# Two-layer token mixer with attention, RWKV, GLA, dense and expert feed-forward

A Trainium2 kernel in raw Bass, and a series of changes to it. Each change is traced through the code, then its result is given.

The sync queue streams weight tiles into a ring of six slots. `mix_full` semaphores announce each fill by a mixer tile, and `tile_used` tells the queue when the Tensor engine is done with such a tile. In each of two layers the Tensor engine projects `hT` and runs the attention, RWKV and GLA branches through eight PSUM banks, while the Scalar and Vector engines evacuate the banks and do the elementwise work. `merge` gates and sums the three branches, and `layer_norm` closes each half of the layer. The channel mixer, dense in layer 0 and eight gated experts in layer 1, runs units of 256 columns in two alternating buffers and accumulates into banks 4 to 7. Semaphores order the engines, and the Vector engine orders its own dependent operations with `chained`, which waits on `dve_chain`, or by waiting on a semaphore that it raised itself.

## The inputs

The reference program's inputs, by name, type and shape:

~~~text
x_prompt: float32 [1, 128, 1024]
x_sample: float32 [1, 128, 1024]
cache_attn_k: float32 [1, 2, 128, 2, 64]
cache_attn_v: float32 [1, 2, 128, 2, 64]
state_rwkv: float32 [1, 2, 2, 4, 64, 64]
state_gla: float32 [1, 2, 2, 4, 32, 64]
c: float32 [1, 1024]
c_ctx: float32 [1024]
w_ada: float32 [2, 1024, 6144]
b_ada: float32 [2, 6144]
w_in: float32 [2, 1024, 5376]
attn_sink: float32 [2, 8]
rwkv_w0: float32 [2, 2, 256]
rwkv_w_a: float32 [2, 2, 1024, 64]
rwkv_w_b: float32 [2, 2, 64, 256]
rwkv_a0: float32 [2, 2, 256]
rwkv_a_a: float32 [2, 2, 1024, 64]
rwkv_a_b: float32 [2, 2, 64, 256]
rwkv_g_a: float32 [2, 1024, 128]
rwkv_g_b: float32 [2, 128, 256]
rwkv_k_k: float32 [2, 256]
rwkv_k_a: float32 [2, 256]
rwkv_r_k: float32 [2, 4, 64]
rwkv_ln_g: float32 [2, 256]
rwkv_ln_b: float32 [2, 256]
gla_gate_a: float32 [2, 2, 1024, 16]
gla_gate_b: float32 [2, 2, 16, 128]
gla_gate_bias: float32 [2, 2, 128]
gla_norm_g: float32 [2, 64]
w_up_a: float32 [2, 512, 1024]
w_up_b: float32 [2, 256, 1024]
w_up_c: float32 [2, 256, 1024]
w_out: float32 [2, 1024, 1024]
ln1_g: float32 [2, 1024]
ln1_b: float32 [2, 1024]
ln2_g: float32 [2, 1024]
ln2_b: float32 [2, 1024]
ffn_w_gate: float32 [1, 1024, 2816]
ffn_w_up: float32 [1, 1024, 2816]
ffn_w_down: float32 [1, 2816, 1024]
moe_router: float32 [1, 1024, 8]
moe_w_gate: float32 [1, 8, 1024, 3584]
moe_w_up: float32 [1, 8, 1024, 3584]
moe_w_down: float32 [1, 8, 3584, 1024]
~~~

## The kernel

This version passes the check below. Parts that the changes do not touch are left out, as marked.

~~~python
from contextlib import ExitStack
import numpy as np
import concourse.bass as bass
from concourse import mybir
ALU = mybir.AluOpType
ACT = mybir.ActivationFunctionType
AX = mybir.AxisListType
F32 = mybir.dt.float32
U32 = mybir.dt.uint32
P = 128
D = 1024
KC = D // P
TOK = 2 * P
L = 2
TW = 256
RING = 6
FF = 2816
FFE = 3584
NE = 8
DENSE_UNITS = FF // TW
EXPERT_UNITS = FFE // TW
MOE_UNITS = NE * EXPERT_UNITS
ADA_TILES = 6 * D // TW
LN_EPS = 1e-5
GN_EPS = 64e-5
ALPHA = (2.0 * L) ** 0.25
LEVELS = 6
SMALL = ["decay_rate", "gate_gla"]
FIRST = SMALL + ["q0", "q1", "kv", "br", "bk", "bv", "cqk", "cv", "cog"]
GATES = [f"gate{i}" for i in range(12)]
PROJ = FIRST + GATES
MIX = PROJ + ["up_a0", "up_a1", "up_b", "up_c"] + [f"out{i}" for i in range(4)]
MIX_DMAS = {"q0": 4, "q1": 4, "decay_rate": 4, "gate_gla": 3, "up_a0": 2, "up_a1": 2}
MIX_TILES = len(MIX)
CST = {}
def build_constants():
    t = np.arange(P)
    row, col = t[:, None], t[None, :]
    parts = []
    def add(name, a):
        CST[name] = (sum(x.shape[1] for x in parts), a.shape[1])
        parts.append(a.astype(np.float32))
    add("ident", row == col)
    add("ones", np.ones((P, P)))
    add("mean_d", np.full((P, P), 1.0 / D))
    add("blk", row // 64 == col // 64)
    add("blkm", (row // 64 == col // 64) / 64.0)
    decay = -np.exp(-0.5)
    le, lt, ge, gt = row <= col, row < col, row >= col, row > col
    first, second = row < 64, row >= 64
    for d, (inc, exc, cen) in enumerate([(le, lt, first), (ge, gt, second)]):
        add(f"tri{d}", np.concatenate([inc * 1.0 - cen, exc * 1.0 - cen], 1) * decay)
        add(f"trig{d}", (inc * 1.0 - cen) / 16.0)
        add(f"cen{d}", cen * decay)
        add(f"ceng{d}", cen / 16.0)
        add(f"mask{d}", np.concatenate([exc, exc, inc, inc], 1))
        pair = (row // 2 == col // 2) & (row != col)
        add(f"lv0T{d}", -1.0 * (exc & pair))
        add(f"lv0{d}", -1.0 * (exc.T & pair))
    for j in range(1, LEVELS + 1):
        add(f"lv{j}", (row // 2 ** (j + 1) == col // 2 ** (j + 1)) & (row // 2 ** j != col // 2 ** j))
    inv = (10000.0 ** (-np.arange(0, 32, 2, dtype=np.float32) / 32)).astype(np.float32)
    pos = np.stack([t // 64, t % 64]).astype(np.float32)
    dim = t % 64
    ang = (pos[dim // 32][:, :] * inv[dim % 16][:, None]).astype(np.float32)
    add("cos", np.cos(ang))
    add("sin", np.sin(ang))
    same = row // 32 == col // 32
    add("rot", 1.0 * (same & (row + 16 == col)) - 1.0 * (same & (row == col + 16)))
    add("hm64", (t[:, None] // 64 == np.arange(2)[None]))
    add("hm32", (t[:, None] // 32 == np.arange(4)[None]))
    add("iota8", np.broadcast_to(np.arange(8), (P, 8)))
    return np.concatenate(parts, 1)
NCST = build_constants().shape[1]
def build_program(nc, ins, outs):
    ctx = ExitStack()
    with ctx:
        def sb(name, shape, dt=F32):
            return ctx.enter_context(nc.sbuf_tensor(name, shape, dt))
        used_names = {}
        def sem(name):
            if name not in used_names:
                used_names[name] = ctx.enter_context(nc.semaphore(name))
            return used_names[name]
# ... lines 85 to 124 left out
        WORK, WIDE = 8832, 9600
# ... lines 126 to 132 left out
        bank = [ctx.enter_context(nc.psum_tensor(f"bank{i}", [P, 512], F32)) for i in range(8)]
        def C(name):
            a, n = CST[name]
            return cst[:, a:a + n]
        def shaped(v, shape):
            names = "abcd"[:len(shape)]
            if len(shape) < 2:
                return v
            return v.rearrange(f"p ({' '.join(names)}) -> p {' '.join(names)}",
                               **{k: n for k, n in zip(names[:-1], shape[:-1])})
        def carver(area, size, start=0):
            at = [start]
            def cut(*shape):
                a, n = at[0], int(np.prod(shape))
                assert a + n <= size, (a, n, size)
                at[0] = a + n
                return shaped(area[:, a:a + n], shape)
            return cut
        def bk(i, *shape):
            return shaped(bank[i][:, 0:int(np.prod(shape))], shape)
# ... lines 153 to 163 left out
        KR = [cut(2, 2, 2, P) for _ in range(2)]
        MTQ = [cut(2, 2, 2, P) for _ in range(2)]
        AKQ = [cut(2, 2, 2, P) for _ in range(2)]
# ... lines 167 to 176 left out
        glog, gtm = cut(512), cut(512)
        EG, EGn, Qh = cut(4, P), cut(4, P), cut(P)
        Qx, KcG, attT = cut(4, 4, P), cut(4, P), cut(4, 4, P)
        K2g, K2gn, s0gc, ecg = cut(2, P), cut(2, P), cut(2, 64), cut(2)
        oc, gsq = cut(512), cut(512)
# ... lines 182 to 185 left out
        hid, sgt = [cut(2, TOK) for _ in range(2)], [cut(2, TOK) for _ in range(2)]
        cut = carver(wide, WIDE)
        gateB, diag = cut(NE, TOK), cut(2, NE, P)
        cut = carver(small, 64)
        lg, top8, idxf, gts = cut(2, 8), cut(2, 8), cut(2, 8), cut(2, 8)
        block = ctx.enter_context(nc.Block())
        def w_tile(l, name):
            w_in = ins["w_in"][l].rearrange("(c p) n -> p c n", p=P)
            if name == "decay_rate":
                return [((slice(None), 64 * d + 128 * a, 64), ins[w][l, d].rearrange("(c p) n -> p c n", p=P))
                        for a, w in enumerate(["rwkv_w_a", "rwkv_a_a"]) for d in range(2)]
            if name == "gate_gla":
                return [((slice(None), 0, P), ins["rwkv_g_a"][l].rearrange("(c p) n -> p c n", p=P))] + [
                    ((slice(None), P + 16 * d, 16), ins["gla_gate_a"][l, d].rearrange("(c p) n -> p c n", p=P))
                    for d in range(2)]
            if name in ("q0", "q1"):
                h0 = 2 * int(name[1])
                return [((slice(None), P * jj + 64 * g, 64), w_in[:, :, 256 * g + 64 * (h0 + jj):256 * g + 64 * (h0 + jj) + 64])
                        for jj in range(2) for g in range(2)]
            t = PROJ.index(name) - len(SMALL)
            return [((slice(None), 0, TW), w_in[:, :, t * TW:(t + 1) * TW])]
        def slot8(s):
            return ring[:, s, :].rearrange("p (c n) -> p c n", c=KC)
        def slot2(s):
            return ring[:, s, :].rearrange("p (c n) -> p c n", c=2)
        fills = {}
        count = [0] * RING
        for l in range(L):
            for i, n in enumerate(MIX):
                count[i % RING] += 16 * MIX_DMAS.get(n, 1)
                fills[(l, n)] = (i % RING, count[i % RING])
        def tile_number(l, name):
            return MIX_TILES * l + MIX.index(name) + 1
        EVAC = {"decay_rate": "act", "gate_gla": "act", "q0": "dve", "q1": "dve", "kv": "dve", "br": "act",
                "bk": "dve", "bv": "act", "cqk": "dve", "cv": "act", "cog": "dve"}
# ... lines 221 to 225 left out
        EV_ACT, EV_DVE = n["act"], n["dve"]
        def evacuated(eng, l, name):
            who, k = evac_at[name]
            eng.wait_ge(sem(f"ev_{who}"), (EV_ACT if who == "act" else EV_DVE) * l + k)
        def dense_loop(eng, unit):
            for par in range(2):
                unit(0, par, par, par, True)
            with eng.Fori(1, DENSE_UNITS // 2) as i:
                for par in range(2):
                    unit(0, i * 2 + par, i * 2 + par, par)
            unit(0, DENSE_UNITS - 1, DENSE_UNITS - 1, 0)
        def moe_loop(eng, unit):
            for par in range(2):
                unit(0, par, par, par, True)
            with eng.Fori(1, EXPERT_UNITS // 2) as i:
                for par in range(2):
                    unit(0, i * 2 + par, i * 2 + par, par)
            with eng.Fori(1, NE) as e:
                with eng.Fori(0, EXPERT_UNITS // 2) as i:
                    for par in range(2):
                        unit(e, i * 2 + par, e * EXPERT_UNITS + i * 2 + par, par)
        @block.sync
        def _(sp):
            for name, dst in [("cT", cT), ("cst", cst), ("xT", xT), ("bada", bada), ("lnp", lnp), ("rv", rv),
                              ("w0row", w0row), ("glbrow", glbrow), ("sinkB", sinkB), ("router", router)]:
                sp.dma_start(dst[:], ins[name]).then_inc(sem("params_in"), 16)
            def layer_params(l):
                if l > 0:
                    sp.wait_ge(sem("gla_out"), l)
                for name, dst in [("wbB", wbB), ("abB", abB), ("gbw", gbw), ("glb", glb), ("s0r", s0r),
                                  ("s0g", s0g), ("kcT", kcT), ("vc", vc)]:
                    sp.dma_start(dst[:], ins[name][:, l]).then_inc(sem("layer_in"), 16)
            layer_params(0)
            ada = ins["w_ada"].rearrange("l (c p) n -> p l c n", p=P)
            turns = ADA_TILES // RING
            def ada_tile(l, i, s):
                sp.dma_start(slot8(s), ada[:, l, :, bass.ds(i * (RING * TW) + s * TW, TW)])\
                    .then_inc(sem(f"ada_full{s}"), 16)
            for s in range(RING):
                ada_tile(0, 0, s)
            for l in range(L):
                with sp.Fori(1 - l, turns) as i:
                    for s in range(RING):
                        sp.wait_ge(sem("ada_used"), i * RING + (l * ADA_TILES + s + 1 - RING))
                        ada_tile(l, i, s)
            def mixer_tiles(l):
                for i, name in enumerate(MIX):
                    s = i % RING
                    if i >= RING:
                        sp.wait_ge(sem("tile_used"), l * MIX_TILES + i - RING + 1)
                    elif l == 0:
                        sp.wait_ge(sem("ada_used"), L * ADA_TILES - RING + s + 1)
                    else:
                        sp.wait_ge(sem("dense_gu_used" if s % 3 < 2 else "dense_d_used"),
                                   DENSE_UNITS if s < 3 else DENSE_UNITS - 1)
                    full = sem(f"mix_full{s}")
                    if name in PROJ:
                        for (_, c0, cn), src in w_tile(l, name):
                            sp.dma_start(slot8(s)[:, :, c0:c0 + cn], src).then_inc(full, 16)
                    elif name.startswith("up_a"):
                        j0 = 2 * int(name[-1])
                        wa = ins["w_up_a"][l].rearrange("(g j d) n -> g d j n", g=2, j=4)
                        for g in range(2):
                            sp.dma_start(slot2(s)[64 * g:64 * g + 64], wa[g, :, j0:j0 + 2, :]).then_inc(full, 16)
                    else:
                        if name in ("up_b", "up_c"):
                            w = ins["w_" + name][l]
                        else:
                            w = ins["w_out"][l][int(name[-1]) * 256:int(name[-1]) * 256 + 256, :]
                        sp.dma_start(slot2(s), w.rearrange("(c p) n -> p c n", p=P)).then_inc(full, 16)
            def unit_loads(kind, u, par, gate, up, down):
                for k, src in enumerate([gate, up, down]):
                    s = 3 * par + k
                    if u is None:
                        last = max(i for i in range(MIX_TILES) if i % RING == s)
                        sp.wait_ge(sem("tile_used"), (MIX_TILES if kind == "moe" else 0) + last + 1)
                    elif k != 1:
                        sp.wait_ge(sem(f"{kind}_{'gu' if k == 0 else 'd'}_used"), u - 1)
                    sp.dma_start(slot8(s) if k < 2 else slot2(s), src).then_inc(sem(f"{kind}_full{s}"), 16)
            mixer_tiles(0)
            dg = ins["ffn_w_gate"][0].rearrange("(c p) n -> p c n", p=P)
            du = ins["ffn_w_up"][0].rearrange("(c p) n -> p c n", p=P)
            dd = ins["ffn_w_down"][0].rearrange("(u c p) n -> p u c n", p=P, c=2)
            def dense_unit(e, r, u, par, first=False):
                cols = bass.ds(u * TW, TW)
                unit_loads("dense", None if first else u, par, dg[:, :, cols], du[:, :, cols],
                           dd[:, bass.ds(u, 1)].rearrange("p u c n -> p (u c) n"))
            dense_loop(sp, dense_unit)
# ... lines 314 to 318 left out
            def moe_unit(e, r, u, par, first=False):
                cols = bass.ds(r * TW, TW)
                unit_loads("moe", None if first else u, par,
                           mg[:, bass.ds(e, 1), :, cols].rearrange("p e c n -> p (e c) n"),
                           mu[:, bass.ds(e, 1), :, cols].rearrange("p e c n -> p (e c) n"),
                           md[:, bass.ds(u, 1)].rearrange("p u c n -> p (u c) n"))
            moe_loop(sp, moe_unit)
            sp.wait_ge(sem("y_ready"), 1)
            sp.dma_start(outs["yT"], xT[:]).then_inc(sem("stored"), 16)
            sp.wait_ge(sem("stored"), 16)
        @block.gpsimd
        def _(pool):
# ... lines 331 to 346 left out
        def _(pe):
            mm = nc.tensor.matmul
            ident = C("ident")
            def acc(out, pairs, **kw):
                for n, (a, b) in enumerate(pairs):
                    last = mm(out, a, b, start=(n == 0), stop=(n == len(pairs) - 1), **kw)
                return last
            pe.wait_ge(sem("silu_c"), 1)
            for l in range(L):
                with pe.Fori(0, ADA_TILES // RING) as i:
                    for s in range(RING):
                        pe.wait_ge(sem(f"ada_full{s}"), i * 16 + 16 + l * 16 * (ADA_TILES // RING))
                        for h in range(2):
                            out = bank[l][:, bass.ds(i * (4 * RING) + (4 * s + 2 * h), 2)]
                            last = acc(out, [(slot8(s)[:, c, P * h:P * h + P], cS[:, c, :]) for c in range(KC)])
                        last.then_inc(sem("ada_used"), 1)
            def project(l, names):
                if names is FIRST:
                    pe.wait_ge(sem("h_ready"), 2 * l + 1)
                for name in names:
                    i = PROJ.index(name)
# ... lines 368 to 384 left out
                    else:
                        for h in range(2):
                            last = acc(b[:, h, :], [(w[:, c, P * h:P * h + P], hT[:, c, :]) for c in range(KC)])
                    last.then_inc(sem("tile_used"), 1)
            def attention(l):
                evacuated(pe, l, "kv")
# ... lines 391 to 530 left out
            def rwkv_norm(l):
                mm(bank[2][:, :], C("blkm"), yT[:, :, :], start=True, stop=True).then_inc(sem("gn_mean"), 1)
                pe.wait_ge(sem("gn_sq"), l + 1)
                mm(bank[3][:, :], C("blkm"), rtmp, start=True, stop=True).then_inc(sem("gn_var"), 1)
# ... lines 535 to 573 left out
            def rows_outer(l, tiles, src, first_bank):
                n = 0
                for name in tiles:
                    s, full = fills[(l, name)]
                    pe.wait_ge(sem(f"mix_full{s}"), full)
                    for c in range(2):
                        for m in range(KC):
                            last = mm(bk(first_bank + m // 2, 2, TOK)[:, m % 2, :], slot2(s)[:, c, P * m:P * m + P],
                                      src[:, n, :], start=(n == 0 and m % 2 == 0),
                                      stop=(n == 2 * len(tiles) - 1), skip_group_check=True)
                        n += 1
                    last.then_inc(sem("tile_used"), 1)
            def merge(l):
                evacuated(pe, l, "gate11")
                evacuated(pe, l, "gate10")
                pe.wait_ge(sem("gla_out"), l + 1)
                rows_outer(l, ["up_a0", "up_a1"], oaT, 0)
                rows_outer(l, ["up_b"], obT, 4)
                pe.wait_ge(sem("up_read"), 3 * l + 1)
                rows_outer(l, ["up_c"], ocT, 0)
                pe.wait_ge(sem("up_read"), 3 * l + 3)
                rows_outer(l, [f"out{i}" for i in range(4)], merged, 4)
            def layer_norm(n):
                pe.wait_ge(sem("ln_y"), n + 1)
                acc(bank[0][:, 0:TOK], [(C("mean_d"), yLN[:, m, :]) for m in range(KC)]).then_inc(sem("ln_mean"), 1)
                pe.wait_ge(sem("ln_sq"), n + 1)
                acc(bank[1][:, 0:TOK], [(C("mean_d"), mtmp[:, m, :]) for m in range(KC)]).then_inc(sem("ln_var"), 1)
            def gate_up(kind, par, k):
                pe.wait_ge(sem(f"{kind}_full{3 * par}"), k * 16)
                for h in range(2):
                    acc(bk(2 * par, 2, TOK)[:, h, :], [(slot8(3 * par)[:, c, P * h:P * h + P], hT[:, c, :])
                                                       for c in range(KC)])
                pe.wait_ge(sem(f"{kind}_full{3 * par + 1}"), k * 16)
                for h in range(2):
                    last = acc(bk(2 * par + 1, 2, TOK)[:, h, :], [(slot8(3 * par + 1)[:, c, P * h:P * h + P], hT[:, c, :])
                                                                  for c in range(KC)])
                last.then_inc(sem(f"{kind}_gu_used"), 1)
            def down(kind, par, k, hid_count):
                pe.wait_ge(sem(f"{kind}_full{3 * par + 2}"), k * 16)
                pe.wait_ge(sem(f"{kind}_hid"), hid_count)
                for c in range(2):
                    for m in range(KC):
                        last = mm(bk(4 + m // 2, 2, TOK)[:, m % 2, :], slot2(3 * par + 2)[:, c, P * m:P * m + P],
                                  hid[par][:, c, :], start=False, stop=False, skip_group_check=True)
                last.then_inc(sem(f"{kind}_d_used"), 1)
            def channel_mixer(l):
                pe.wait_ge(sem("h_ready"), 2 * l + 2)
                kind, units = ("dense", DENSE_UNITS) if l == 0 else ("moe", MOE_UNITS)
                if l == 1:
                    for st in range(2):
                        last = acc(bank[st][:, 0:NE], [(hT[:, c, P * st:P * st + P], router[:, c, :])
                                                       for c in range(KC)])
                    last.then_inc(sem("logits_done"), 1)
                    pe.wait_ge(sem("diag_ready"), 1)
                    for st in range(2):
                        for q in range(2):
                            last = mm(bank[4 + 2 * st + q][:, :], C("ones"), diag[:, st, 4 * q:4 * q + 4, :],
                                      start=True, stop=True)
                    last.then_inc(sem("gates_done"), 1)
                    pe.wait_ge(sem("gateB_ready"), 1)
                for b in range(4):
                    mm(bank[4 + b][:, :], zeros[:, 0:P], zeros[:, :], start=True, stop=False,
                       skip_group_check=True)
                gate_up(kind, 0, 1)
                def turn(i):
                    for par in (1, 0):
                        if par == 0 or not isinstance(i, int):
                            pe.wait_ge(sem(f"{kind}_hid"), i * 2 + (0 if par else 1))
                        gate_up(kind, par, i + (1 if par else 2))
                        down(kind, 1 - par, i + 1, i * 2 + (1 if par else 2))
                turn(0)
                with pe.Fori(1, (units - 1) // 2) as i:
                    turn(i)
                if units % 2 == 0:
                    pe.wait_ge(sem(f"{kind}_hid"), units - 2)
                    gate_up(kind, 1, units // 2)
                    down(kind, 0, units // 2, units - 1)
                    down(kind, 1, units // 2, units)
                else:
                    down(kind, 0, (units + 1) // 2, units)
            for l in range(L):
                project(l, FIRST)
                attention(l)
                rwkv_inputs(l)
                for st in range(2):
                    rwkv_stream(l, st)
                rwkv_norm(l)
                gla(l)
# ... lines 662 to 667 left out
        def _(act):
            af = nc.scalar.activation
            steps = [0]
            def chained(ins):
                steps[0] += 1
                ins.then_inc(sem("act_chain"), 1)
                act.wait_ge(sem("act_chain"), steps[0])
# ... lines 675 to 677 left out
            def square_root(buf):
                roots[0] += 1
                act.wait_ge(sem("root_in"), roots[0])
                af(buf, buf, ACT.Sqrt).then_inc(sem("root_out"), 1)
            def project(l, names):
                for name in names:
                    if EVAC[name] != "act" and name != "cog":
                        continue
                    act.wait_ge(sem("tile_used"), tile_number(l, name))
                    b = bk(PROJ.index(name) % 2, 2, TOK)
                    done = sem("ev_act")
# ... lines 689 to 702 left out
            def attention(l):
                act.wait_ge(sem("max_ready"), l + 1)
                for h in range(8):
# ... lines 706 to 708 left out
                    af(pL[:, h, :], bk(4 + j, 2, 256)[:, g, :], ACT.Exp, bias=mneg[:, 8 + h:9 + h],
                       scale=0.125, accum_out=den[:, 8 + h:9 + h])
                af(esink, esink, ACT.Exp).then_inc(sem("probs_exp"), 1)
                act.wait_ge(sem("probsT_done"), l + 1)
                for b, n in [(7, 12), (2, 16), (3, 20)]:
# ... lines 714 to 743 left out
            def gla(l):
                act.wait_ge(sem("gabs_ready"), l + 1)
                chained(af(glog, glog, ACT.Exp))
                af(glog, glog, ACT.Ln, bias=1.0).then_inc(sem("gln_ready"), 1)
                act.wait_ge(sem("gcum_done"), l + 1)
                af(ecg, bank[4][:, 0:2], ACT.Exp)
                af(EG, bk(3, 4, P), ACT.Exp)
                af(EGn, bk(3, 4, P), ACT.Exp, scale=-1.0).then_inc(sem("gdecay_ready"), 1)
            def unit_sigmoid(kind):
                def unit(e, r, u, par, first=False):
                    act.wait_ge(sem(f"{kind}_gu_used"), u + 1)
                    if not first:
                        act.wait_ge(sem(f"{kind}_hid"), u - 1)
                    af(sgt[par], bk(2 * par, 2, TOK), ACT.Sigmoid).then_inc(sem(f"{kind}_sig"), 1)
                return unit
# ... lines 759 to 774 left out
        def _(dve):
            v = nc.vector
            steps = [0]
            def chained(ins):
                steps[0] += 1
                ins.then_inc(sem("dve_chain"), 1)
                dve.wait_ge(sem("dve_chain"), steps[0])
            mul = lambda o, a, b: v.tensor_tensor(o, a, b, ALU.mult)
            add = lambda o, a, b: v.tensor_tensor(o, a, b, ALU.add)
            sub = lambda o, a, b: v.tensor_tensor(o, a, b, ALU.subtract)
            def scaled(o, a, s1, s2=None):
                return v.tensor_scalar(o, a, s1, s2, ALU.mult, ALU.add) if s2 is not None else \
                    v.tensor_scalar(o, a, s1, None, ALU.mult)
            def over(a, n, axis=1):
                x = a.unsqueeze(axis)
                shape = list(x.shape)
                shape[axis] = n
                return x.to_broadcast(shape)
            roots = [0]
            def inverse_root(buf, source, eps):
                roots[0] += 1
                v.tensor_scalar(buf, source, eps, None, ALU.add).then_inc(sem("root_in"), 1)
                dve.wait_ge(sem("root_out"), roots[0])
                chained(v.reciprocal(buf, buf))
# ... lines 799 to 810 left out
            def modulate(l, sub_layer):
                for m in range(KC):
                    for st in range(2):
                        sh, sc = mod[:, l, 24 * sub_layer + m, st:st + 1], mod[:, l, 24 * sub_layer + 8 + m, st:st + 1]
                        last = scaled(hT[:, m, P * st:P * st + P], xT[:, m, P * st:P * st + P], sc, sh)
                last.then_inc(sem("h_ready"), 1)
            def project(l):
                for name in FIRST:
                    if EVAC[name] != "dve":
                        continue
                    dve.wait_ge(sem("tile_used"), tile_number(l, name))
                    i = PROJ.index(name) % 2
                    b = bk(i, 2, TOK)
# ... lines 824 to 841 left out
            def attention(l):
# ... lines 843 to 851 left out
                for g in range(2):
                    scaled(kxL[:, g, 0:P], krot, hm[:, g:g + 1])
                    scaled(kxL[:, g, P:256], kcT[:, :], hm[:, g:g + 1])
                    last = scaled(kxP[:, g, :], kT[:, 0:P], hm[:, g:g + 1])
                last.then_inc(sem("attn_in"), 1)
                dve.wait_ge(sem("scores_done"), l + 1)
                for j in range(4):
                    v.tensor_reduce(mneg[:, 8 + 2 * j:10 + 2 * j], bk(4 + j, 2, 256), AX.X, ALU.max)
                for b in range(2):
                    last = v.tensor_reduce(mneg[:, 4 * b:4 * b + 4], bk(2 + b, 4, P), AX.X, ALU.max)
                chained(last)
                for st in range(2):
                    last = v.scalar_tensor_tensor(mneg[:, 8 * st:8 * st + 8], mneg[:, 8 * st:8 * st + 8], 0.125,
                                                  sinkB[:, l, :], ALU.mult, ALU.max)
                chained(last)
                for st in range(2):
                    last = sub(esink[:, 8 * st:8 * st + 8], sinkB[:, l, :], mneg[:, 8 * st:8 * st + 8])
                chained(last)
                scaled(mneg, mneg, -1.0).then_inc(sem("max_ready"), 1)
                dve.wait_ge(sem("probs_exp"), l + 1)
                chained(add(den, den, esink))
                chained(v.reciprocal(den, den))
                mul(pP, pP, over(den[:, 0:8], P, 2))
                mul(pL, pL, over(den[:, 8:16], 256, 2)).then_inc(sem("probs_ready"), 1)
                dve.wait_ge(sem("probsT_done"), l + 1)
                for b in range(3):
                    last = v.tensor_copy(pT[:, 4 * b:4 * b + 4, :], bk(4 + b, 4, P))
                last.then_inc(sem("probsT_dve"), 1)
                dve.wait_ge(sem("attn_done"), l + 1)
                v.tensor_copy(oaT[:, 0:2, :], bk(2, 2, TOK))
                v.tensor_copy(oaT[:, 2:4, :], bk(3, 2, TOK)).then_inc(sem("attn_out"), 1)
            def rwkv_inputs(l):
                evacuated(dve, l, "bv")
                par = lambda i: rv[:, l, i:i + 1]
                for c in range(2):
                    last = scaled(kapT[:, c, :], kfT[:, c, :], par(4 + c))
                chained(last)
                mul(rtmp, kapT, kapT).then_inc(sem("kk_sq"), 1)
# ... lines 890 to 893 left out
                for d in range(2):
                    mul(akT[:, d], aT[:, d], kapT)
                    for c in range(2):
                        last = scaled(ktT[:, d, c, :], aT[:, d, c, :], par(6 + c), omk[:, l, c:c + 1])
                chained(last)
                for d in range(2):
# ... lines 900 to 903 left out
                for c in range(2):
                    last = scaled(rtmp2[:, c, :], rtmp2[:, c, :], par(8 + c))
                last.then_inc(sem("bonus_in"), 1)
                dve.wait_ge(sem("vn_done"), l + 1)
# ... lines 908 to 910 left out
            def rwkv_stream(l, st):
# ... lines 912 to 942 left out
                for j in range(1, LEVELS + 1):
# ... lines 944 to 947 left out
                    for d in range(2):
                        dve.wait_ge(sem(f"inv_TP{d}"), n)
                        sub(Tm[d], Tm[d], bk(3 + 3 * d, 4, P))
                        sub(TmT[d], TmT[d], bk(4 + 3 * d, 4, P)).then_inc(sem(f"inv_T{d}"), 1)
                if st == 0:
                    dve.wait_ge(sem("x_done"), 2 * k)
                    for d in range(2):
                        for c in range(2):
                            e = 2 * d + c
                            scaled(K2T[:, 0, e, :], KcR[d][:, c, :], elast[:, e:e + 1])
                            last = scaled(K2T[:, 1, e, :], Bc[d][:, c, :], elast[:, e:e + 1])
                    last.then_inc(sem("k2_ready"), 1)
                    dve.wait_ge(sem("k2T_done"), l + 1)
# ... lines 961 to 964 left out
            def rwkv_norm(l):
                dve.wait_ge(sem("gn_mean"), l + 1)
                chained(sub(yT, yT, bk(2, 2, TOK)))
                mul(rtmp, yT, yT).then_inc(sem("gn_sq"), 1)
                dve.wait_ge(sem("gn_var"), l + 1)
                inverse_root(rtmp2, bk(3, 2, TOK), GN_EPS)
                chained(mul(yT, yT, rtmp2))
                for c in range(2):
                    last = scaled(yT[:, c, :], yT[:, c, :], rv[:, l, 10 + c:11 + c], rv[:, l, 12 + c:13 + c])
                chained(last)
                chained(add(yT, yT, bonT))
                mul(obT[:], yT, gT).then_inc(sem("rwkv_out"), 1)
            def gla(l):
                dve.wait_ge(sem("gl_done"), l + 1)
                v.tensor_scalar(gtm, bank[2][:, :], 0.0, None, ALU.min)
                chained(v.tensor_scalar(glog, bank[2][:, :], 0.0, None, ALU.max))
                sub(glog, gtm, glog).then_inc(sem("gabs_ready"), 1)
                dve.wait_ge(sem("gln_ready"), l + 1)
                sub(glog, gtm, glog).then_inc(sem("glog_ready"), 1)
                dve.wait_ge(sem("gdecay_ready"), l + 1)
                for st in range(2):
                    for d in range(2):
                        x = 2 * st + d
                        cols = slice(P * st, P * st + P)
                        mul(KcG[:, x, :], ckT[:, cols], EGn[:, x, :])
                        chained(v.scalar_tensor_tensor(Qh, cqT[:, cols], 32.0 ** -0.5, EG[:, x, :],
                                                       ALU.mult, ALU.mult))
                        for h in range(4):
                            last = scaled(Qx[:, x, h, :], Qh, C("hm32")[:, h:h + 1])
                        chained(last)
                for d in range(2):
                    end = P - 1 if d == 0 else 0
                    scaled(s0gc[:, d, :], s0g[:, d, :], ecg[:, d:d + 1])
                    last = scaled(K2g[:, d, :], KcG[:, d, :], EG[:, d, end:end + 1])
                last.then_inc(sem("gq_ready"), 1)
                dve.wait_ge(sem("att_done"), l + 1)
                for x in range(4):
                    last = mul(attT[:, x], bk(4 + x, 4, P), over(C(f"mask{x % 2}")[:, 256:384], 4))
                last.then_inc(sem("att_ready"), 1)
                dve.wait_ge(sem("go_done"), l + 1)
                chained(v.tensor_copy(oc, bank[2][:, :]))
                mul(gsq, oc, oc).then_inc(sem("gsq_ready"), 1)
                dve.wait_ge(sem("k2g_done"), l + 1)
                v.tensor_copy(K2gn, bk(3, 2, P)).then_inc(sem("k2g_ready"), 1)
                dve.wait_ge(sem("gs_done"), l + 1)
                v.tensor_copy(gstate[:], bk(4, 2, 256)).then_inc(sem("gstate_ready"), 1)
                dve.wait_ge(sem("gms_done"), l + 1)
                inverse_root(gtm, bank[5][:, :], LN_EPS)
                chained(mul(oc, oc, gtm))
                v.scalar_tensor_tensor(ocT[:], shaped(oc, (2, TOK)), rv[:, l, 14:15], ogs[:], ALU.mult, ALU.mult)\
                    .then_inc(sem("gla_out"), 1)
            def merge(l):
                evacuated(dve, l, "gate11")
                for br, tile in enumerate(["up_a1", "up_b", "up_c"]):
                    dve.wait_ge(sem("tile_used"), tile_number(l, tile))
                    if br > 0:
                        dve.wait_ge(sem("up_read"), 3 * l + br)
                    for b in range(4):
                        ps = bk((4 if br == 1 else 0) + b, 2, TOK)
                        gate = sg[:, 8 * br + 2 * b:8 * br + 2 * b + 2, :]
                        last = mul((merged if br == 0 else mtmp)[:, 2 * b:2 * b + 2, :], ps, gate)
                    if br > 0:
                        chained(last)
                        last = add(merged, merged, mtmp)
                    last.then_inc(sem("up_read"), 1)
                chained(v.tensor_scalar(xT[:], xT[:], ALPHA, None, ALU.mult))
            def layer_norm(n, tile_sem, tile_count, last_norm=False):
                l, half = n // 2, n % 2
                dve.wait_ge(sem(tile_sem), tile_count)
                for m in range(KC):
                    for st in range(2):
                        cols = slice(P * st, P * st + P)
                        last = v.scalar_tensor_tensor(yLN[:, m, cols], bk(4 + m // 2, 2, TOK)[:, m % 2, cols],
                                                      mod[:, l, 24 * half + 16 + m, st:st + 1], xT[:, m, cols],
                                                      ALU.mult, ALU.add)
                last.then_inc(sem("ln_y"), 1)
                dve.wait_ge(sem("ln_mean"), n + 1)
                chained(sub(yLN, yLN, over(bank[0][:, 0:TOK], KC)))
                mul(mtmp, yLN, yLN).then_inc(sem("ln_sq"), 1)
                dve.wait_ge(sem("ln_var"), n + 1)
                inverse_root(rstd, bank[1][:, 0:TOK], LN_EPS)
                chained(mul(yLN, yLN, over(rstd, KC)))
                for m in range(KC):
                    last = scaled(xT[:, m, :], yLN[:, m, :], lnp[:, l, 2 * half, m:m + 1],
                                  lnp[:, l, 2 * half + 1, m:m + 1])
                if last_norm:
                    last.then_inc(sem("y_ready"), 1)
                else:
                    chained(last)
            def unit_hidden(kind):
                def unit(e, r, u, par, first=False):
                    dve.wait_ge(sem(f"{kind}_sig"), u + 1)
                    if not first:
                        dve.wait_ge(sem(f"{kind}_d_used"), u - 1)
                    hop(kind, u, mul(sgt[par], sgt[par], bk(2 * par, 2, TOK)), 0)
                    ins = mul(hid[par], sgt[par], bk(2 * par + 1, 2, TOK))
                    if kind == "moe":
                        hop(kind, u, ins, 1)
                        gate = gateB[:, bass.ds(e, 1), :].to_broadcast([P, 2, TOK])
                        ins = mul(hid[par], hid[par], gate)
                    ins.then_inc(sem(f"{kind}_hid"), 1)
                return unit
            def hop(kind, u, ins, k):
                per = 2 if kind == "moe" else 1
                ins.then_inc(sem(f"{kind}_step"), 1)
                dve.wait_ge(sem(f"{kind}_step"), u * per + (k + 1))
            def route():
# ... lines 1072 to 1081 left out
                v.tensor_copy(idxf, idxu[:])
                sub(small[:, 0:2], top8[:, :, 1], top8[:, :, 0]).then_inc(sem("gap_ready"), 1)
                dve.wait_ge(sem("gap_exp"), 1)
                chained(v.tensor_scalar(small[:, 2:4], small[:, 0:2], 1.0, None, ALU.add))
                chained(v.reciprocal(small[:, 2:4], small[:, 2:4]))
                chained(mul(small[:, 0:2], small[:, 0:2], small[:, 2:4]))
# ... lines 1088 to 1094 left out
                for st in range(2):
                    for e in range(NE):
                        last = scaled(diag[:, st, e, :], C("ident"), gts[:, st, e:e + 1])
                last.then_inc(sem("diag_ready"), 1)
                dve.wait_ge(sem("gates_done"), 1)
                for st in range(2):
                    for q in range(2):
                        last = v.tensor_copy(gateB[:, 4 * q:4 * q + 4, P * st:P * st + P],
                                             bk(4 + 2 * st + q, 4, P))
                last.then_inc(sem("gateB_ready"), 1)
            for l in range(L):
                modulate(l, 0)
                project(l)
                attention(l)
                rwkv_inputs(l)
                for st in range(2):
                    rwkv_stream(l, st)
                rwkv_norm(l)
                gla(l)
                merge(l)
                layer_norm(2 * l, "tile_used", tile_number(l, "out3"))
                modulate(l, 1)
                dve.wait_ge(sem("h_ready"), 2 * l + 2)
                v.tensor_scalar(xT[:], xT[:], ALPHA, None, ALU.mult)
                if l == 0:
                    dense_loop(dve, unit_hidden("dense"))
                    layer_norm(1, "dense_d_used", DENSE_UNITS)
                else:
                    route()
                    moe_loop(dve, unit_hidden("moe"))
                    layer_norm(3, "moe_d_used", MOE_UNITS, last_norm=True)
def lay_out(x):
    def chunks(a):
        a = np.asarray(a)
        a = a.reshape(a.shape[:-1] + (a.shape[-1] // P, P))
        return np.ascontiguousarray(np.moveaxis(a, -1, 0))
    g = {}
    xs = np.concatenate([x["x_prompt"][0], x["x_sample"][0]], 0)
# ... lines 1133 to 1147 left out
    sink = x["attn_sink"].reshape(L, 2, 4).transpose(0, 2, 1).reshape(1, L, 8)
    g["sinkB"] = np.ascontiguousarray(np.broadcast_to(sink, (P, L, 8)))
    def on_diagonal(a):
        _, nd, r, n = a.shape
        out = np.zeros((nd * r, L, nd * n), a.dtype)
        for d in range(nd):
            out[d * r:(d + 1) * r, :, d * n:(d + 1) * n] = a[:, d].transpose(1, 0, 2)
        return out
# ... lines 1156 to 1170 left out
OUTS = {"yT": (P, KC, TOK), "kT": (L, P, P), "v": (L, P, P), "rwkv": (1, L, 2, 4, 64, 64), "gla": (1, L, 2, 4, 32, 64)}
def kernel(**inputs):
# ... lines 1173 to 1177 left out
    ins = {n: nc.dram_tensor(f"in_{n}", a.shape, mybir.dt.from_np(a.dtype), kind="ExternalInput").ap()
           for n, a in arrays.items()}
    outs = {n: nc.dram_tensor(f"out_{n}", s, F32, kind="ExternalOutput").ap() for n, s in OUTS.items()}
# ... lines 1181 to 1188 left out
~~~

## The check

Each version is built for the chip and then run in the instruction-level simulator with its race detector on. The run must end, and the outputs must be finite and agree with the reference within bounds. A version can fail by a data race (a PSUM bank conflict among them), a semaphore race, a deadlock, NaN or inf, wrong values, a read of memory that it has not written, or a refusal by the build. The simulator fills memory that was never written with NaN and refuses most reads of bytes that still belong to an earlier tile.

## Change 1, to the kernel above

~~~diff
--- before.py
+++ after.py
@@ -635,15 +635,12 @@
                     mm(bank[4 + b][:, :], zeros[:, 0:P], zeros[:, :], start=True, stop=False,
                        skip_group_check=True)
                 gate_up(kind, 0, 1)
-                def turn(i):
+                body = (units - 1) // 2
+                with pe.Fori(0, body) as i:
                     for par in (1, 0):
-                        if par == 0 or not isinstance(i, int):
-                            pe.wait_ge(sem(f"{kind}_hid"), i * 2 + (0 if par else 1))
+                        pe.wait_ge(sem(f"{kind}_hid"), i * 2 + (0 if par else 1))
                         gate_up(kind, par, i + (1 if par else 2))
                         down(kind, 1 - par, i + 1, i * 2 + (1 if par else 2))
-                turn(0)
-                with pe.Fori(1, (units - 1) // 2) as i:
-                    turn(i)
                 if units % 2 == 0:
                     pe.wait_ge(sem(f"{kind}_hid"), units - 2)
                     gate_up(kind, 1, units // 2)
@@ -865,8 +862,7 @@
                                                   sinkB[:, l, :], ALU.mult, ALU.max)
                 chained(last)
                 for st in range(2):
-                    last = sub(esink[:, 8 * st:8 * st + 8], sinkB[:, l, :], mneg[:, 8 * st:8 * st + 8])
-                chained(last)
+                    sub(esink[:, 8 * st:8 * st + 8], sinkB[:, l, :], mneg[:, 8 * st:8 * st + 8])
                 scaled(mneg, mneg, -1.0).then_inc(sem("max_ready"), 1)
                 dve.wait_ge(sem("probs_exp"), l + 1)
                 chained(add(den, den, esink))
@@ -990,8 +986,7 @@
                         chained(v.scalar_tensor_tensor(Qh, cqT[:, cols], 32.0 ** -0.5, EG[:, x, :],
                                                        ALU.mult, ALU.mult))
                         for h in range(4):
-                            last = scaled(Qx[:, x, h, :], Qh, C("hm32")[:, h:h + 1])
-                        chained(last)
+                            scaled(Qx[:, x, h, :], Qh, C("hm32")[:, h:h + 1])
                 for d in range(2):
                     end = P - 1 if d == 0 else 0
                     scaled(s0gc[:, d, :], s0g[:, d, :], ecg[:, d:d + 1])
@@ -1017,8 +1012,6 @@
                 evacuated(dve, l, "gate11")
                 for br, tile in enumerate(["up_a1", "up_b", "up_c"]):
                     dve.wait_ge(sem("tile_used"), tile_number(l, tile))
-                    if br > 0:
-                        dve.wait_ge(sem("up_read"), 3 * l + br)
                     for b in range(4):
                         ps = bk((4 if br == 1 else 0) + b, 2, TOK)
                         gate = sg[:, 8 * br + 2 * b:8 * br + 2 * b + 2, :]
@@ -1114,7 +1107,6 @@
                 merge(l)
                 layer_norm(2 * l, "tile_used", tile_number(l, "out3"))
                 modulate(l, 1)
-                dve.wait_ge(sem("h_ready"), 2 * l + 2)
                 v.tensor_scalar(xT[:], xT[:], ALPHA, None, ALU.mult)
                 if l == 0:
                     dense_loop(dve, unit_hidden("dense"))
~~~

The change folds the peeled first turn of the channel mixer's loop into `pe.Fori` and removes Vector-engine waits after the `esink` subtraction, after the `Qx` writes, on `up_read` in `merge`, and on `h_ready` before `xT` is scaled. Two things are to be checked: whether `esink` is complete when `max_ready` releases its reader, and whether `merged` and `mtmp` stay correctly ordered across the three branches of `merge`.

`esink` is written by two `sub` operations and read by `af(esink, esink, ACT.Exp)` after the Scalar engine's wait on `max_ready`. That increment rides on `scaled(mneg, mneg, -1.0)`, which follows both on the strict FIFO Vector queue, so `esink` is complete.

In `merge`, branch 1's `chained(last)` follows the `merged` products and covers them. Branch 2 writes `mtmp` with no wait for branch 1's `add(merged, merged, mtmp)`, which reads it. This is a second fault, but `merge` comes after `attention`.

The two `sub` operations read `mneg`, columns 0 to 7 and 8 to 15. `scaled(mneg, mneg, -1.0)` then overwrites all 16, and the last `chained` wait precedes both reads. The Trainium skill's page "VectorE: DVE Perf Modes" states that the flush between Vector operations is not a data-visibility fence, and between Vector operations the detector accepts only a wait or an explicit drain as order. It meets this write after read in layer 0, ahead of those on `Qh`, `mtmp` and `xT`.

Verdict: it fails with a data race.

Result: the version failed with a data race.

~~~text
RaceCondition: Single-core race (core 0)
WRITE(work) without proper synchronization with prior op READ(work) which is DVE instruction #55, but this WRITE is only synchronized with DVE instructions through #54.
Prior Instruction I-4241 : DVE TensorTensor wait:S[dve_chain]>=8 out=[dt.float32@work_set+7456:[[8832, 128], [1, 8]]] in=[dt.float32@sinkB_set:[[16, 128], [1, 8]], dt.float32@work_set+7424:[[8832, 128], [1, 8]]] op=AluOpType.subtract 
Current Instruction I-4243 : DVE TensorScalarPtr out=[dt.float32@work_set+7424:[[8832, 128], [1, 16]]] in=[dt.float32@work_set+7424:[[8832, 128], [1, 16]], -1] op0=AluOpType.mult reverse0=False op1=AluOpType.bypass reverse1=False apply_transpose=False is_tensor_scalar_addr=False is_scalar_tensor_tensor=False is_tensor_tensor_scan=False negate_second_output=False  update:S[max_ready]++1
~~~

## Change 2, to the kernel above

~~~diff
--- before.py
+++ after.py
@@ -30,7 +30,7 @@
 GATES = [f"gate{i}" for i in range(12)]
 PROJ = FIRST + GATES
 MIX = PROJ + ["up_a0", "up_a1", "up_b", "up_c"] + [f"out{i}" for i in range(4)]
-MIX_DMAS = {"q0": 4, "q1": 4, "decay_rate": 4, "gate_gla": 3, "up_a0": 2, "up_a1": 2}
+MIX_DMAS = {"decay_rate": 4, "gate_gla": 3, "up_a0": 2, "up_a1": 2}
 MIX_TILES = len(MIX)
 CST = {}
 def build_constants():
@@ -635,15 +635,12 @@
                     mm(bank[4 + b][:, :], zeros[:, 0:P], zeros[:, :], start=True, stop=False,
                        skip_group_check=True)
                 gate_up(kind, 0, 1)
-                def turn(i):
+                body = (units - 1) // 2
+                with pe.Fori(0, body) as i:
                     for par in (1, 0):
-                        if par == 0 or not isinstance(i, int):
-                            pe.wait_ge(sem(f"{kind}_hid"), i * 2 + (0 if par else 1))
+                        pe.wait_ge(sem(f"{kind}_hid"), i * 2 + (0 if par else 1))
                         gate_up(kind, par, i + (1 if par else 2))
                         down(kind, 1 - par, i + 1, i * 2 + (1 if par else 2))
-                turn(0)
-                with pe.Fori(1, (units - 1) // 2) as i:
-                    turn(i)
                 if units % 2 == 0:
                     pe.wait_ge(sem(f"{kind}_hid"), units - 2)
                     gate_up(kind, 1, units // 2)
~~~

The change folds the peeled first turn of the channel mixer's loop into `pe.Fori` and removes the `q0` and `q1` entries from `MIX_DMAS`. Two things are to be checked: whether the folded loop's `hid` waits at `i` = 0 ask only for counts that can be reached, and whether the `mix_full` counts in `fills` equal 16 for every DMA that `w_tile` makes `mixer_tiles` queue.

At `i` = 0 the half with `par` = 1 asks `hid` for 0, its starting value. `down` for unit 0 then asks for 1, and so does the wait at `par` = 0. The Vector engine raises that count after unit 0, whose `gate_up(kind, 0, 1)` stands before the loop. It raises the 2 that `down` for unit 1 asks for after unit 1, whose `gate_up` stands earlier in the same turn, so every count is reachable.

For `q0`, `w_tile` still returns four pieces, two values of `jj` by two of `g`. `mixer_tiles` queues one DMA per piece, each adding 16. `q0` is index 2 of `MIX`, so it takes `mix_full2` to 64. `MIX_DMAS.get(n, 1)` now gives 1, and `fills[(0, "q0")]` is slot 2 at count 16.

The Trainium skill's page "DMA: Bandwidth & Descriptors" has a DMA's engines post their increments separately, so DMAs in flight on one semaphore fill each other's count. A wait for 16 can pass after the first piece or on shares of several, with columns of `q0` not landed. `up_c`, fifth in slot 2, records 80 where 128 is due.

Verdict: it fails with a semaphore race.

Result: the version failed with a semaphore race.

~~~text
SemaphoreRace: PE (I-957) waits for semaphore $111 mix_full2 >= 16, which can be met by SP (I-200) (incremented it to 16) and also by SP (I-203) (incremented it to 64): on hardware the wait may pass after either.
~~~

## Change 3, to the kernel above

~~~diff
--- before.py
+++ after.py
@@ -635,15 +635,12 @@
                     mm(bank[4 + b][:, :], zeros[:, 0:P], zeros[:, :], start=True, stop=False,
                        skip_group_check=True)
                 gate_up(kind, 0, 1)
-                def turn(i):
+                body = (units - 1) // 2
+                with pe.Fori(0, body) as i:
                     for par in (1, 0):
-                        if par == 0 or not isinstance(i, int):
-                            pe.wait_ge(sem(f"{kind}_hid"), i * 2 + (0 if par else 1))
+                        pe.wait_ge(sem(f"{kind}_hid"), i * 2 + (0 if par else 1))
                         gate_up(kind, par, i + (1 if par else 2))
                         down(kind, 1 - par, i + 1, i * 2 + (1 if par else 2))
-                turn(0)
-                with pe.Fori(1, (units - 1) // 2) as i:
-                    turn(i)
                 if units % 2 == 0:
                     pe.wait_ge(sem(f"{kind}_hid"), units - 2)
                     gate_up(kind, 1, units // 2)
~~~

The change replaces the separate first turn of the channel mixer on the Tensor engine with a `pe.Fori` loop that starts at 0 and waits on `hid` in both halves of every turn. Two things are to be checked: whether the added wait at `i` = 0 asks for a count already reached, and whether the loop and its tail still pass each unit to `gate_up` and `down` exactly once.

At `i` = 0 the half with `par` = 1 now waits for `hid` to reach `i * 2 + 0`, which is 0 and holds from the start. The half with `par` = 0 waits for 1, as the peeled turn did. The `down(kind, 0, 1, 1)` just before it has already waited for 1, and the Vector engine raises that count after unit 0, whose `gate_up(kind, 0, 1)` stands before the loop.

Unit u uses buffer u mod 2 with fill count u // 2 + 1. Turn `i` runs `gate_up` for units 2i + 1 and 2i + 2, and `down` for units 2i and 2i + 1. The dense mixer has 11 units and `body` 5: `gate_up` covers 0 to 10, the loop's `down` covers 0 to 9, and the odd tail takes unit 10.

The expert mixer has 112 units and `body` 55. The loop ends with `gate_up` at 110 and `down` at 109. The even tail runs `gate_up` for 111 and `down` for 110 and 111. Each unit passes once through both.

Verdict: it passes the check.

Result: the version passed the check.

## Change 4, on top of change 3

~~~diff
--- before.py
+++ after.py
@@ -272,7 +272,8 @@
                 for i, name in enumerate(MIX):
                     s = i % RING
                     if i >= RING:
-                        sp.wait_ge(sem("tile_used"), l * MIX_TILES + i - RING + 1)
+                        j = i - RING + (MIX[i - RING] == "q0")
+                        sp.wait_ge(sem("tile_used"), l * MIX_TILES + j + 1)
                     elif l == 0:
                         sp.wait_ge(sem("ada_used"), L * ADA_TILES - RING + s + 1)
                     else:
~~~

The change makes `mixer_tiles` wait for a `tile_used` count one higher before it refills the ring slot that held `q0`. Two things are to be checked: whether the new count still guarantees that the matmuls reading `q0` have finished with the slot, and whether the Tensor engine can reach that count without any tile the sync queue issues after this wait.

`MIX` begins `decay_rate`, `gate_gla`, `q0`, `q1`, so `q0` is index 2 in slot 2, and only `i` = 8, `cqk`, is affected. There `j` is 3, and the wait asks for 31 * l + 4 where it asked for 31 * l + 3. The Tensor engine adds one to `tile_used` on the last matmul of each tile, in the order of `MIX`. The Trainium skill's page "TensorE: Matmul & The Clock Gate" states that matmuls complete in program order, so the fourth increment follows every read of `q0`.

That increment needs tiles 0 to 3, which the sync queue issues at `i` = 0 to 3, ahead of this wait. `project` takes its names in order, so no earlier matmul reads `cqk`. The tiles before `q1` are evacuated by engines whose waits on `tile_used` ask the layer for 1, 2 and 3.

The waits at `i` = 6 and 7 ask for 1 and 2, and the one at `i` = 9 already asks for 4. No circle of waits can close.

Verdict: it passes the check.

Result: the version passed the check.

## Change 5, on top of change 3

~~~diff
--- before.py
+++ after.py
@@ -987,8 +987,7 @@
                         chained(v.scalar_tensor_tensor(Qh, cqT[:, cols], 32.0 ** -0.5, EG[:, x, :],
                                                        ALU.mult, ALU.mult))
                         for h in range(4):
-                            last = scaled(Qx[:, x, h, :], Qh, C("hm32")[:, h:h + 1])
-                        chained(last)
+                            scaled(Qx[:, x, h, :], Qh, C("hm32")[:, h:h + 1])
                 for d in range(2):
                     end = P - 1 if d == 0 else 0
                     scaled(s0gc[:, d, :], s0g[:, d, :], ecg[:, d:d + 1])
~~~

The change removes the Vector engine's wait on its own `dve_chain` after the four head-masked writes of `Qx` in `gla`. Two things are to be checked: whether the reads of `Qh` by those writes precede the next pass's overwrite of `Qh`, and whether every write of `Qx` is complete when `gq_ready` is raised by a later instruction.

`Qh` is a single buffer, `cut(P)`, used by all four passes x = 0 to 3. Each pass writes it in `chained(v.scalar_tensor_tensor(Qh, ...))`, waits for that write, and reads it in four `scaled` operations. After those reads nothing is now raised or awaited before the next pass overwrites `Qh`. Pass 1 issues `mul(KcG[:, x, :], ckT[:, cols], EGn[:, x, :])` and then overwrites `Qh`. The newest count the Vector engine has waited for is the one raised by pass 0's write of `Qh`, which precedes all four reads. No semaphore orders those reads before the overwrite.

The writes of `Qx` all come before the last `scaled(K2g[:, d, :], ...)`, which raises `gq_ready`. The Vector queue is strict FIFO, so its increment covers them, pass 3's included.

The break is therefore the write of `Qh` in pass 1 of layer 0. Between Vector operations the detector takes only a wait or an explicit drain as order and reports a data race.

Verdict: it fails with a data race.

Result: the version failed with a data race.

~~~text
RaceCondition: Single-core race (core 0)
WRITE(work) without proper synchronization with prior op READ(work) which is DVE instruction #256, but this WRITE is only synchronized with DVE instructions through #252.
Prior Instruction I-4542 : DVE TensorScalarPtr out=[dt.float32@work_set+2560:[[8832, 128], [1, 128]]] in=[dt.float32@work_set+2048:[[8832, 128], [1, 128]], dt.float32@cst_set+4105:[[4114, 128], [1, 1]]] op0=AluOpType.mult reverse0=False op1=AluOpType.bypass reverse1=False apply_transpose=False is_tensor_scalar_addr=False is_scalar_tensor_tensor=False is_tensor_tensor_scan=False negate_second_output=False 
[cut]
~~~
